# A change to a kernel

A Trainium2 kernel in raw Bass. Each change is traced through the code before it is run; then its result is given, and at the end why.

## The inputs

From the reference program:

~~~python
D_MODEL = 1024
BATCH = 1
SEQ = 512
DEPTH = 2
DEC_BATCH = 8
DEC_SEQ = 8
PAST_LEN = 4096
PAGE_SIZE = 128
R_HEADS = 6
R_DK = 64
R_DV = 64
G_HEADS = 6
G_DK = 32
G_DV = 64
G_RANK = 16
G_NORMALIZER = 16.0
M_HEADS = 4
M_DK = 64
M_DV = 64
CONV_W = 4
R_W = R_HEADS * R_DV
G_W = G_HEADS * G_DV
M_W = M_HEADS * M_DV
D_MIX = R_W + G_W + M_W
X_HEADS = 4
X_HD = D_MODEL // X_HEADS
N_MEM = 256
D_FF = int(math.ceil(8 * D_MODEL / 3 / 256)) * 256
CHUNK = 128
EPS = 1e-6
ROPE_BASE = 10000.0
IN_SIZES = (R_HEADS * R_DK, R_HEADS * R_DK, R_W, R_W,
            G_HEADS * G_DK, G_HEADS * G_DK, G_W, G_W, G_RANK,
            2 * M_HEADS * M_DK, M_W, M_W, M_HEADS, M_HEADS)
D_IN = sum(IN_SIZES)
SPLIT_POINTS = tuple(int(v) for v in np.cumsum(IN_SIZES)[:-1])
kernel_name = 'hybrid_ret_gla_mlstm_step'
~~~

The reference program's inputs, by name, type and shape:

~~~text
x_prompt: float32 [1, 512, 1024]
x_sample: float32 [8, 8, 1024]
state_ret: float32 [2, 8, 6, 64, 64]
state_gla: float32 [2, 8, 6, 32, 64]
state_mlstm_C: float32 [2, 8, 4, 64, 64]
state_mlstm_n: float32 [2, 8, 4, 64]
state_mlstm_m: float32 [2, 8, 4]
state_mlstm_conv: float32 [2, 8, 3, 512]
cache_mem_k: float32 [2, 8, 256, 4, 256]
cache_mem_v: float32 [2, 8, 256, 4, 256]
mem_prompt: float32 [1, 256, 1024]
g_mix: float32 [2, 1024]
w_in: float32 [2, 1024, 3736]
w_ga2: float32 [2, 16, 192]
b_ga: float32 [2, 192]
conv_w: float32 [2, 4, 512]
conv_b: float32 [2, 512]
b_i: float32 [2, 4]
b_f: float32 [2, 4]
g_ret: float32 [2, 384]
g_gla: float32 [2, 384]
g_mlstm: float32 [2, 256]
w_out: float32 [2, 1024, 1024]
g_xattn: float32 [2, 1024]
g_mem: float32 [2, 1024]
w_xq: float32 [2, 1024, 1024]
w_xk: float32 [2, 1024, 1024]
w_xv: float32 [2, 1024, 1024]
w_xo: float32 [2, 1024, 1024]
g_ffn: float32 [2, 1024]
w_gate: float32 [2, 1024, 2816]
w_up: float32 [2, 1024, 2816]
w_down: float32 [2, 2816, 1024]
g_final: float32 [1024]
~~~

## The kernel

This version passes the check below. Parts that the changes do not touch are left out, as marked.

~~~python
import math
from contextlib import ExitStack
import numpy as np
import concourse.bass as bass
from concourse import mybir
from concourse.alu_op_type import AluOpType as ALU
D = 1024
SEQ, DEC_B, DEC_S, PAST = 512, 8, 8, 4096
NS = DEC_B * DEC_S
NT = SEQ + NS
HALF = NT // 2
DEPTH = 2
KB = D // 128
# ... lines 14 to 17 left out
CH = 128
NC = SEQ // CH
PAIRS = 8
Z_PAIRS = (3, 0, 2)
EPS = 1e-6
GROUPS = ((0, 3), (3, 3), (6, 2))
VW = 768 + 4 * 65
STEPS = [(c, g) for c in range(NC + 1) for g in range(3)]
# ... lines 26 to 32 left out
SCORE_BANK, KEY_BANK, LAST_BANK = (0, 6), (4, 5), (2, 3)
# ... lines 34 to 49 left out
COL = {"kd": 0, "kds": 6, "half": 12, "batch": 14, "cd": 22, "cds": 25, "final": 28, "bd4": 36}
NCOL = 40
# ... lines 52 to 54 left out
PER = {
    "split_done": 122,
    "unit_done": 122,     "kv_used": 8, "const_loaded": 64, "masks_loaded": 96, "kdg_ready": 2, "mem_loaded": 16, "vecs_loaded": 16, "xt_loaded": 16, "mem_used": 16,
# ... lines 58 to 60 left out
    "m_stored": 16, "kmem_loaded": 32, "y_stored": 16,
    "wh_ready": 122, "sq_ready": 24, "sq_used": 24, "stat_done": 3, "rs_var": 3, "rs_sqrt": 3,
    "rs_ready": 3, "rtok_done": 1, "rtok_ready": 1, "xh_ready": 24, "xl_ready": 24, "gemm_evac": 106,
    "v_evac": 10, "v_ones": 1, "rope_done": 6, "conv_sum": 4, "conv_out": 4, "conv_saved": 2,
# ... lines 65 to 71 stand in the diff
    "oh_ready": 8, "ol_ready": 8, "as_done": 4, "nmx_ready": 4, "p_exp": 4, "pn_ready": 4, "pt_done": 4,
# ... lines 73 to 79 stand in the diff
    return (CH * c, CH) if c < NC else (SEQ, NS)
class Signal:
    def __init__(self, nc, ctx, name, base=0):
        self.sem = ctx.enter_context(nc.semaphore(name))
        self.name, self.base, self.per, self.count = name, base, PER.get(name, 0), 0
    def tick(self, n=1):
        self.count += n
        return n
    def at(self, layer, k=None):
        return self.base + (self.count if k is None else layer * self.per + k)
def build(nc, t, o):
    ctx = ExitStack()
    with ctx:
        def sig(name, base=0):
            return Signal(nc, ctx, name, base)
# ... lines 95 to 99 left out
        def place(name, shape, at, dt=f32):
            return nc.alloc_sbuf_tensor_at(name, shape, dt, offset=at)
# ... lines 102 to 104 left out
        r_x = region(4 * KB * NT)
# ... lines 106 to 109 left out
        r_xh, r_xl = region(4 * KB * NT), region(4 * KB * NT)
        XH, XL = place("XH", [128, KB, NT], r_xh, f32r), place("XL", [128, KB, NT], r_xl, f32r)
# ... lines 112 to 122 left out
        r_q, r_k, r_g, r_v = region(18432), region(18432), region(18432), region(4 * 5 * VW)
        QT, KT = place("QT", [128, PAIRS, NT], r_q), place("KT", [128, PAIRS, NT], r_k)
        GT, V = place("GT", [128, PAIRS, NT], r_g), place("V", [128, NC + 1, VW], r_v)
# ... lines 126 to 137 left out
        IDENT, ONES = sb("IDENT", [128, 128]), sb("ONES", [128, 128])
# ... lines 139 to 143 left out
        VECS, COLS = sb("VECS", [128, 64]), sb("COLS", [128, NCOL])
# ... lines 145 to 147 left out
        ST = sb("ST", [128, PAIRS, 130])
        r_mix = region(12288)
        SMX = place("SMX", [128, 2, 768], r_mix)
        KTT = place("KTT", [128, 2, 384], r_mix + 6144)
# ... lines 152 to 155 left out
        SW = place("SW", [128, 2, NT], r_mix + 6912)
        r_e = region(9216)
        COS, SIN = place("COS", [128, NT], r_e), place("SIN", [128, NT], r_e + 2304)
# ... lines 159 to 167 stand in the diff
            [r_g + 4096 * i for i in range(4)] + [r_v + 4096 * i for i in range(5)] + [r_mix + 8192]
            + [r_xh + 4096 * i for i in range(4)])]
        FT = place("FT", [128, 4, NT], r_e)
# ... lines 171 to 174 left out
        KG = place("KG", [128, 3, 4, 128], r_kk)
        QB = place("QB", [128, 2, 3, 288], r_kk)
# ... lines 177 to 187 left out
        PS = ctx.enter_context(nc.psum_tensor("PS", [128, 8 * 512], f32))
        def bank(b, lo=0, n=512):
            return PS[:, 512 * b + lo:512 * b + lo + n]
        def heads_of(grp, c):
            return (2 * GROUPS[grp][1], CH) if c < NC else (GROUPS[grp][1], 2 * NS)
        def halves(pair):
            return PS[:, 1024 * pair:1024 * pair + 1024].rearrange("p (h x) -> p h x", h=2)[:, :, 0:HALF]
        def two(ap):
            return ap.rearrange("p (h x) -> p h x", h=2)
        def exponents(par, c):
            if c < NC:
                return bank(SCORE_BANK[par] + 1).rearrange("p (h i) -> p h i", h=4)
            return bank(7, 0, 256)[0:NS].rearrange("p (h i) -> p h i", h=4)
        def output_bank(s):
            return SCORE_BANK[s % 2] + 1 if STEPS[s][0] < NC else LAST_BANK[s % 2]
        def back_place(s):
            if s < 3 * NC - 2:
                return SCORE_BANK[(s + 2) % 2], 0
# ... lines 206 to 211 stand in the diff
            if STEPS[s][0] < NC:
                return KEY_BANK[s % 2]
            return (0, 1, 4)[p] if STEPS[s][1] < 2 else (6, 5, 4)[p]
# ... lines 215 to 217 left out
        def spread(ap, shape, *axes):
            for a in axes:
                ap = ap.unsqueeze(a)
            return ap.broadcast_to(shape)
# ... lines 222 to 232 left out
        mem_used = sig("mem_used")
# ... lines 234 to 293 left out
        gdexp_ready = sig("gdexp_ready")
        gk_diff = sig("gk_diff")
        gk_exp = sig("gk_exp")
# ... lines 297 to 303 stand in the diff
        wi_done = sig("wi_done")
        wi_used = sig("wi_used")
        enm_done = sig("enm_done")
# ... lines 307 to 310 left out
        ma_done = sig("ma_done")
# ... lines 312 to 315 left out
        mb_done = sig("mb_done")
# ... lines 317 to 323 left out
        st_done = sig("st_done")
# ... lines 325 to 352 left out
        swap_done = [sig(f"swap_done{i}") for i in range(2)]
        dve_step = sig("dve_step")
        act_step = sig("act_step")
# ... lines 356 to 362 stand in the diff
                sp.dma_start(XT[:, 2 * i:2 * i + 2, :], t["x"][:, 2 * i:2 * i + 2, :]).then_inc(x_loaded[i].sem, 16)
            sp.dma_start(VECS[:, 0:NVEC], t["vecs"][0]).then_inc(vecs_loaded.sem, 16)
            for l in range(DEPTH):
# ... lines 366 to 380 left out
                def own_values_out(b):
                    r = slice(DEC_S * b, DEC_S * b + DEC_S)
                    sp.dma_start(diag.ap()[r, 0:12, b, :],
                                 V[r, NC, 0:768].rearrange("t (h v) -> t h v", h=12)).then_inc(diag_stored.sem, 16)
                    sp.dma_start(diag.ap()[r, 12:16, b, :],
                                 V[r, NC, 768:VW].rearrange("t (h v) -> t h v", h=4)[:, :, 0:64]).then_inc(diag_stored.sem, 16)
                def own_values_in(pair):
                    loaded = vb_loaded[1 if 3 <= pair < 6 else 0]
                    sp.dma_start(VB[pair][:, :, :, :], diag.ap()[:, 2 * pair:2 * pair + 2, :, :]).then_inc(loaded.sem, 16)
# ... lines 390 to 461 left out
                for n in range(6, MEM_UNITS):
                    sp.wait_ge(mem_used.sem, mem_used.at(l, n - 3))
# ... lines 464 to 470 left out
                sp.wait_ge(mb_done.sem, mb_done.at(l, 9))
                sp.wait_ge(diag_stored.sem, diag_stored.at(l, 256))
                sp.dma_start(SCG[:, :, :, :], t["sc"][l, :, 3:6]).then_inc(scg_loaded.sem, 16)
# ... lines 474 to 485 stand in the diff
                sp.dma_start(o["mem_v"][l], VOUT[:, :, :]).then_inc(vout_stored.sem, 16)
# ... lines 487 to 492 stand in the diff
                                      prompt_state(0, 6, 64, half)).then_inc(st_stored.sem, 16)
                    sp.dma_start(o["p_st"][l, 64 * half:64 * half + 64, 6:8, 0:65],
                                      prompt_state(6, 2, 65, half)).then_inc(st_stored.sem, 16)
                sp.wait_ge(mb_done.sem, mb_done.at(l, 13))
                own_values_in(6)
                own_values_in(7)
                sp.wait_ge(st_done.sem, st_done.at(l, 13))
                sp.dma_start(o["s_st"][l, :, 0:3], SC[:, :, :, :]).then_inc(sc_stored.sem, 16)
                sp.wait_ge(mb_done.sem, mb_done.at(l, 14))
                sp.dma_start(XT[:, :, :], t["x"] if l == 0 else o["y"]).then_inc(xt_loaded.sem, 16)
                units("out", "w_out", 3, 5)
                sp.wait_ge(st_done.sem, st_done.at(l, 14))
                sp.dma_start(o["s_st"][l, :, 3:6], SCG[:, :, :, :]).then_inc(sc_stored.sem, 16)
                sp.wait_ge(st_done.sem, st_done.at(l, 15))
# ... lines 507 to 515 left out
                sp.wait_ge(gated.sem, gated.at(l, len(STEPS)))
# ... lines 517 to 547 left out
        def _(pe):
            def mm(out, lhsT, rhs, start, stop):
                return nc.tensor.matmul(out, lhsT=lhsT, rhs=rhs, start=start, stop=stop)
# ... lines 551 to 556 left out
            for l in range(DEPTH):
# ... lines 558 to 640 left out
                for pp in range(2):
# ... lines 642 to 645 left out
                    last.then_inc(wi_done.sem, 1)
                pe.wait_ge(enm_ready.sem, enm_ready.at(l, 1))
# ... lines 648 to 652 left out
                last.then_inc(enm_done.sem, 1)
# ... lines 654 to 658 left out
                def memory_keys(b):
# ... lines 660 to 665 left out
                    last.then_inc(mem_used.sem, 1)
                def memory_values(n):
# ... lines 668 to 677 left out
                    last.then_inc(mem_used.sem, 1)
# ... lines 679 to 682 left out
                pe.wait_ge(wi_used.sem, wi_used.at(l, 2))
# ... lines 684 to 687 left out
                def scores(s):
                    c, grp = STEPS[s]
                    p0, n = GROUPS[grp]
                    t0, L = chunk_of(c)
                    q = SCORE_BANK[s % 2]
                    if s >= 2:
# ... lines 694 to 701 stand in the diff
                        pe.wait_ge(pre_done.sem, pre_done.at(l, 2 * c + 2 if c < NC else 2 * c + 1))
                        if c == NC:
# ... lines 704 to 716 stand in the diff
                                k = KGS[r, p, :] if grp == 1 else KT[r, p0 + p, t0:t0 + L]
                                b, at = own_scores(grp, e)
                                mm(bank(b, at + 64 * p, L)[0:L], k, QT[r, p0 + p, t0:t0 + L], True, True)
                def keys(s):
                    c, grp = STEPS[s]
                    p0, n = GROUPS[grp]
                    t0, L = chunk_of(c)
                    if grp == 1:
                        pe.wait_ge(kdg_ready.sem, kdg_ready.at(l, 1 if c == 0 else 2))
                    if 2 <= s < 3 * NC + 2:
                        pe.wait_ge(st_done.sem, st_done.at(l, s - 1))
                    kb, at = key_place(s)
                    for p in range(n):
                        src = KDG[:, p, t0:t0 + L] if grp == 1 else KT[:, p0 + p, t0:t0 + L]
                        last = nc.tensor.transpose(bank(kb, at + 128 * p, 128)[0:L], src, IDENT[:, :])
                    last.then_inc(ma_done.sem, 1)
                def outputs(s):
                    c, grp = STEPS[s]
                    p0, n = GROUPS[grp]
                    t0, L = chunk_of(c)
# ... lines 737 to 742 stand in the diff
                        for e in range(2):
                            vcol = 128 * (p0 + p) + 64 * e if grp < 2 else 768 + 130 * p + 65 * e
# ... lines 745 to 753 stand in the diff
                    p0, n = GROUPS[grp]
                    ob, par = output_bank(s), s % 2
                    W = 65 if grp == 2 else 64
# ... lines 757 to 764 left out
                    sm = SMX[0:NS, par, 0:256 * n].rearrange("p (q e i) -> p q e i", q=n, e=2)
                    for p in range(n):
# ... lines 767 to 772 left out
                        for e in range(2):
                            vcol = 128 * (p0 + p) + 64 * e if grp < 2 else 768 + 130 * p + 65 * e
# ... lines 775 to 778 left out
                    if grp >= 1:
                        pe.wait_ge(st_done.sem, st_done.at(l, 3 * NC + grp))
# ... lines 781 to 787 left out
                    last.then_inc(mb_done.sem, 1)
                def back(s):
# ... lines 790 to 796 left out
                    elif s == 3 * NC:
                        pe.wait_ge(sm_ready.sem, sm_ready.at(l, len(STEPS)))
# ... lines 799 to 972 left out
        def _(pool):
            nc.gpsimd.memset(ZERO[:, :], 0.0).then_inc(diag_zero.sem, 1)
            for l in range(DEPTH):
# ... lines 976 to 984 left out
                for s, (c, grp) in enumerate(STEPS):
# ... lines 986 to 988 left out
                    par = 6 * (s % 2)
# ... lines 990 to 1002 left out
        def _(act):
            def do(out, in_, func, **kw):
                return nc.scalar.activation(out, in_, func, **kw)
# ... lines 1006 to 1008 left out
            for l in range(DEPTH):
# ... lines 1010 to 1089 left out
                do(R1[:, :], FM[:, :], ACT.Abs).then_inc(act_step.sem, act_step.tick())
                upper("v", 7)
                act.wait_ge(act_step.sem, act_step.at(l))
                do(R1[:, :], R1[:, :], ACT.Exp, scale=-1.0).then_inc(act_step.sem, act_step.tick())
                act.wait_ge(act_step.sem, act_step.at(l))
                do(R1[:, :], R1[:, :], ACT.Ln, bias=1.0).then_inc(f_exp.sem, 1)
                act.wait_ge(w_diff.sem, w_diff.at(l, 1))
                do(R2[:, :], R2[:, :], ACT.Exp).then_inc(w_ready.sem, 1)
                act.wait_ge(mout_ready.sem, mout_ready.at(l, 1))
                do(IM[:, :], IM[:, :], ACT.Exp).then_inc(enm_ready.sem, 1)
                evacuate_v(1)
                def memory_key_copy(b):
                    stored = kout_stored[b % 2]
                    act.wait_ge(mem_used.sem, mem_used.at(l, b + 1))
                    act.wait_ge(stored.sem, stored.at(l, 16 * (b // 2)))
                    do(KOUT[:, b % 2, :], bank(LAST_BANK[b % 2], 0, NMEM), ACT.Copy).then_inc(mk_out.sem, 1)
                def memory_value_copy(ch):
                    act.wait_ge(mem_used.sem, mem_used.at(l, 12 + 4 * ch))
# ... lines 1108 to 1118 left out
                do(GA[:, :, :], GA[:, :, :], ACT.Exp, scale=-1.0).then_inc(act_step.sem, act_step.tick())
                act.wait_ge(act_step.sem, act_step.at(l))
# ... lines 1121 to 1123 left out
                do(small("gcd", 36), small("gend", 36), ACT.Exp, scale=1.0 / 16).then_inc(act_step.sem, act_step.tick())
                do(KGS[:, :, :], GB[:, :, SEQ:NT], ACT.Exp, scale=-1.0 / 16).then_inc(act_step.sem, act_step.tick())
                do(GA[:, :, :], GB[:, :, :], ACT.Exp, scale=1.0 / 16).then_inc(gexp_ready.sem, 1)
                memory_key_copy(1)
                act.wait_ge(gdiff_ready.sem, gdiff_ready.at(l, 1))
# ... lines 1129 to 1152 stand in the diff
                        do(XH[:, p, :], GT[:, p, :], ACT.Copy).then_inc(oh_ready.sem, 1)
                decay_keys(1)
# ... lines 1155 to 1167 stand in the diff
                        act.wait_ge(dm_ready.sem, dm_ready.at(l, c + 1))
                        d = SMX[0:L, i % 2, 0:512].rearrange("p (q i) -> p q i", q=4)[:, :, 0:L]
                        do(d, d, ACT.Exp).then_inc(dexp_ready.sem, 1)
                    if i == len(STEPS):
                        outputs_upper(0, 3)
                    if i >= 1:
                        s = i - 1
                        n, L = heads_of(STEPS[s][1], STEPS[s][0])
                        w = 64 * n
# ... lines 1177 to 1182 stand in the diff
                outputs_upper(6, 8)
                act.wait_ge(sc_stored.sem, sc_stored.at(l, 48))
                next_norm(1, "xattn", "out")
                root(1)
                def sample_exp(h):
                    act.wait_ge(xmx_ready.sem, xmx_ready.at(l, h + 1))
                    for st in range(2):
                        last = do(SS[:, h, st, :], bank(4 + h, NMEM * st, NMEM), ACT.Exp, scale=1.0 / 16,
                                  bias=small("mxs", 1, 2 * h + st), accum_out=small("sums", 1, 2 * h + st))
                    last.then_inc(xexp_ready.sem, 1)
                def prompt_exp(tc):
# ... lines 1194 to 1196 left out
                    for h in range(4):
                        at = 4 * (tc % 2) + h
                        last = do(PX[:, tc % 2, h, :], bank(2 * (tc % 2) + h // 2, 256 * (h % 2), 256), ACT.Exp,
                                  scale=1.0 / 16, bias=small("mx", 1, at), accum_out=small("sum", 1, at))
# ... lines 1201 to 1207 left out
                def prompt_upper(b):
                    act.wait_ge(pv_done.sem, pv_done.at(l, b + 1))
                    do(XH[:, b, 0:SEQ], bank(b % 4), ACT.Copy).then_inc(ah_ready.sem, 1)
# ... lines 1211 to 1275 left out
        def _(dve):
# ... lines 1277 to 1284 left out
            for l in range(DEPTH):
# ... lines 1286 to 1383 left out
                for b in range(IN_BLOCKS):
# ... lines 1385 to 1397 left out
                    elif b < 18:
# ... lines 1399 to 1402 left out
                        ps = bank(2 * r + 1, SEQ - HALF, NS).rearrange("p (b t) -> p b t", b=DEC_B)
                        last = tt(US[:, j, :, 3:11], ps, rs, ALU.mult)
                    else:
                        dst, scale = (QT, 32 ** -0.5) if b % 2 == 0 else (KT, 1.0)
# ... lines 1407 to 1449 left out
                ts(KT[:, 6:8, :], KT[:, 6:8, :], 0.125, None, ALU.mult).then_inc(conv_scaled.sem, 1)
# ... lines 1451 to 1457 left out
                dve.wait_ge(gate_ready.sem, gate_ready.at(l, PAIRS))
                ts(FM[:, :], FM[:, :], BIF[:, 1:2], None, ALU.add).then_inc(dve_step.sem, dve_step.tick())
                dve.wait_ge(dve_step.sem, dve_step.at(l))
                ts(IM[:, :], IM[:, :], BIF[:, 0:1], None, ALU.add).then_inc(f_ready.sem, 1)
# ... lines 1462 to 1464 left out
                V_.tensor_tensor_scan(R2[:, :], MRESET[:, :], FM[:, :], 0.0, ALU.mult, ALU.add).then_inc(dve_step.sem, dve_step.tick())
# ... lines 1466 to 1474 left out
                V_.tensor_tensor_scan(R1[:, :], MNEG[:, :], IM[:, :], 0.0, ALU.add, ALU.max).then_inc(dve_step.sem, dve_step.tick())
# ... lines 1476 to 1483 left out
                ts(R2[:, 0:CH], R1[:, 0:CH], -1.0, None, ALU.mult).then_inc(dve_step.sem, dve_step.tick())
                for c in range(1, NC):
                    ts(R2[:, CH * c:CH * c + CH], R1[:, CH * c:CH * c + CH], -1.0, R1[:, CH * c - 1:CH * c],
                            ALU.mult, ALU.add).then_inc(dve_step.sem, dve_step.tick())
                tt(R2[:, SEQ:NT].rearrange("p (b t) -> p b t", b=DEC_B),
                                    spread(M0[:, :], [4, DEC_B, DEC_S], 2),
# ... lines 1490 to 1495 stand in the diff
                dve.wait_ge(dve_step.sem, dve_step.at(l))
                V_.memset(ROWS[32:36, :], 1.0).then_inc(dve_step.sem, dve_step.tick())
                V_.tensor_copy(ROWS[0:4, :], FM[:, :]).then_inc(dve_step.sem, dve_step.tick())
                ts(ROWS[64:68, :], R1[:, :], -1.0, None, ALU.mult).then_inc(dve_step.sem, dve_step.tick())
                V_.tensor_copy(RHS[0:4, :, :], spread(COLS[0:4, COL["bd4"]:COL["bd4"] + 4], [4, 4, 128], 2)).then_inc(dve_step.sem, dve_step.tick())
                dve.wait_ge(masks_loaded.sem, 6 * 16)
                for p in range(3):
                    tt(QI[:, p, 0:SEQ].rearrange("p (c i) -> p c i", c=NC),
                            QT[:, p, 0:SEQ].rearrange("p (c i) -> p c i", c=NC),
                            spread(QD[:, p, :], [128, NC, CH], 1), ALU.mult).then_inc(dve_step.sem, dve_step.tick())
                    last = tt(QI[:, p, SEQ:NT].rearrange("p (b i) -> p b i", b=DEC_B),
                              QT[:, p, SEQ:NT].rearrange("p (b i) -> p b i", b=DEC_B),
# ... lines 1508 to 1511 left out
                for pp in range(2):
                    dve.wait_ge(wi_done.sem, wi_done.at(l, pp + 1))
                    b0 = (6, 0)[pp]
                    wi = PS[:, 512 * b0:512 * b0 + 1024].rearrange("p (h x) -> p h x", h=2)
                    tt(two(QI[:, 6 + pp, :]), wi[:, :, 0:HALF], two(QT[:, 6 + pp, :]), ALU.mult).then_inc(dve_step.sem, dve_step.tick())
# ... lines 1517 to 1521 left out
                    V_.tensor_copy(
                        small("mscale", 8, 12 * pp + NC),
                        wi[:, 1, at:at + NS].rearrange("p (b t) -> p b t", b=DEC_B)[:, :, 7]).then_inc(wi_used.sem, 1)
                dve.wait_ge(enm_done.sem, enm_done.at(l, 1))
# ... lines 1526 to 1531 left out
                for p in range(3):
                    V_.tensor_tensor_scan(GB[:, p, :], GRESET[:, :], ZB[:, p, :], 0.0, ALU.mult, ALU.add).then_inc(dve_step.sem, dve_step.tick())
# ... lines 1534 to 1539 left out
                V_.tensor_copy(gend[:, :, 0:NC], chunks[:, :, :, CH - 1]).then_inc(dve_step.sem, dve_step.tick())
# ... lines 1541 to 1576 left out
                def before_end(s):
# ... lines 1578 to 1580 left out
                    t0, L = chunk_of(c)
# ... lines 1582 to 1597 left out
                V_.tensor_copy(QT[:, 3:6, SEQ:NT], QI[:, 3:6, SEQ:NT]).then_inc(dve_step.sem, dve_step.tick())
                stt(KGS[:, :, :], KGS[:, :, :], CAP, KT[:, 3:6, SEQ:NT], ALU.min, ALU.mult).then_inc(dve_step.sem, dve_step.tick())
                V_.memset(V[:, :, 768:VW].rearrange("p c (h v) -> p c h v", h=4)[:, :, :, 64:65], 1.0).then_inc(v_ones.sem, 1)
                dve.wait_ge(gdexp_ready.sem, gdexp_ready.at(l, 1))
                tt(QT[:, 3:6, 0:SEQ], QT[:, 3:6, 0:SEQ], ZD[:, :, :], ALU.mult).then_inc(g_ready.sem, 1)
                before_end(1)
                def decayed_keys(start, stop):
                    dve.wait_ge(gk_exp.sem, gk_exp.at(l, 1))
                    tt(KDG[:, :, start:stop], KDG[:, :, start:stop], KT[:, 3:6, start:stop], ALU.mult).then_inc(kdg_ready.sem, 1)
                decayed_keys(0, CH)
                def mask_scores(s, meanwhile):
                    c, grp = STEPS[s]
                    p0, n = GROUPS[grp]
                    L, q, par = chunk_of(c)[1], SCORE_BANK[s % 2], s % 2
                    kb, ka = key_place(s)
                    sm = SMX[0:L, par, 0:256 * n].rearrange("p (h i) -> p h i", i=CH)[:, :, 0:L]
                    kt = KTT[0:L, par, 0:128 * n]
                    if s >= 2:
                        dve.wait_ge(mb_done.sem, mb_done.at(l, s - 1))
                        dve.wait_ge(ss_ready.sem, ss_ready.at(l, s - 1))
                        dve.wait_ge(st_done.sem, st_done.at(l, s - 1))
                    if grp == 2:
                        dve.wait_ge(d_ready.sem, d_ready.at(l, c + 1))
                        if c == NC:
                            dve.wait_ge(ma_done.sem, ma_done.at(l, s + 1))
                        d = SMX[0:L, par, 0:512].rearrange("p (q i) -> p q i", q=4)[:, :, 0:L]
                        mask = (NMASK if c < NC else NMASKS)[0:L, 0:L]
                        stt(d, exponents(par, c), 0.0,
                                               spread(mask, [L, 4, L], 1), ALU.min, ALU.add).then_inc(dm_ready.sem, 1)
                        meanwhile()
                        dve.wait_ge(dexp_ready.sem, dexp_ready.at(l, c + 1))
                    dve.wait_ge(ma_done.sem, ma_done.at(l, s + 1))
                    head = [L, n, 2, 64]
                    if grp == 2:
# ... lines 1632 to 1634 left out
                        else:
                            V_.tensor_reduce(small("wk", 4)[0:L], d.rearrange("p q (b t) -> p q b t", b=DEC_B)[:, :, :, 7],
                                                AX.X, ALU.add).then_inc(dve_step.sem, dve_step.tick())
                            dve.wait_ge(dve_step.sem, dve_step.at(l))
                            wk = small("wk", 4)[0:L].rearrange("p (q e) -> p q e", e=2).unsqueeze(3)
                        tt(kt.rearrange("p (q e d) -> p q e d", q=n, e=2), keys, wk.broadcast_to(head), ALU.mult).then_inc(dve_step.sem, dve_step.tick())
                        dve.wait_ge(dve_step.sem, dve_step.at(l))
                    else:
                        keys = bank(kb, ka, 384)[0:L]
                        if grp == 0:
                            kd = COLS[0:L, COL["kd" if c < NC else "kds"]:COL["kd" if c < NC else "kds"] + 6]
                            tt(kt.rearrange("p (h d) -> p h d", h=6), keys.rearrange("p (h d) -> p h d", h=6),
# ... lines 1647 to 1661 stand in the diff
                                return x.rearrange("p (q e) i -> p q e i", e=2)[:, :, e, :]
                            b, at = own_scores(grp, e)
                            last = tt(of_head(sm), bank(b, at, 64 * n)[0:L].rearrange("p (q i) -> p q i", q=n),
# ... lines 1665 to 1667 left out
                    if grp == 0 and c == NC:
                        last.then_inc(dve_step.sem, dve_step.tick())
                        dve.wait_ge(dve_step.sem, dve_step.at(l))
                        last = tt(sm, sm, spread(CMASKS[:, :], [L, 2 * n, L], 1), ALU.mult)
# ... lines 1672 to 1674 left out
                def take_outputs(s):
                    c, grp = STEPS[s]
                    ob, par = output_bank(s), s % 2
                    n, L = heads_of(grp, c)
                    dve.wait_ge(mb_done.sem, mb_done.at(l, s + 1))
                    if s >= 2:
                        dve.wait_ge(mx_done.sem, mx_done.at(l, s - 1))
                    if grp < 2:
                        V_.tensor_copy(OC[0:L, par, 0:64 * n], bank(ob, 0, 64 * n)[0:L]).then_inc(oc_ready.sem, 1)
                    else:
# ... lines 1685 to 1693 left out
                        tt(OC[0:L, par, 0:64 * n].rearrange("p (h v) -> p h v", h=n), od[:, :, 0:64],
                                              spread(den, [L, n, 64], 2), ALU.mult).then_inc(oc_ready.sem, 1)
                def update_state(s):
                    c, grp = STEPS[s]
                    p0, n = GROUPS[grp]
                    par = s % 2
# ... lines 1700 to 1720 stand in the diff
                    if grp == 0:
                        for p in range(n):
                            last = stt(SC[:, p, :, :].rearrange("p b v -> p (b v)"), SC[:, p, :, :].rearrange("p b v -> p (b v)"),
                                       COLS[:, COL["cds"] + p:COL["cds"] + p + 1], bank(update_bank(s, p)), ALU.mult, ALU.add)
                            if p < n - 1:
                                last.then_inc(dve_step.sem, dve_step.tick())
                    elif grp == 1:
                        cd = small("gcd", 36).rearrange("p (q c) -> p q c", q=3)[:, :, NC:NC + DEC_B]
                        tt(SCG[:, :, :, :], SCG[:, :, :, :], spread(cd, [128, 3, DEC_B, 64], 3), ALU.mult).then_inc(dve_step.sem, dve_step.tick())
                        dve.wait_ge(dve_step.sem, dve_step.at(l))
                        for p in range(n):
                            last = tt(SCG[:, p, :, :], bank(update_bank(s, p)).rearrange("p (b v) -> p b v", b=DEC_B), SCG[:, p, :, :],
# ... lines 1733 to 1735 left out
                    else:
                        cd = small("mscale", 24).rearrange("p (q c) -> p q c", q=2)[:, :, NC:NC + DEC_B]
                        tt(SCM[:, :, :, :], SCM[:, :, :, :], spread(cd, [128, 2, DEC_B, 65], 3), ALU.mult).then_inc(dve_step.sem, dve_step.tick())
                        dve.wait_ge(dve_step.sem, dve_step.at(l))
                        for p in range(n):
                            tt(SCM[:, p, :, 0:64], bank(update_bank(s, p)).rearrange("p (b v) -> p b v", b=DEC_B),
                                    SCM[:, p, :, 0:64], ALU.add).then_inc(dve_step.sem, dve_step.tick())
                        last = tt(SCM[:, :, :, 64], bank(update_bank(s, 2), 0, 16).rearrange("p (q b) -> p q b", q=2),
                                  SCM[:, :, :, 64], ALU.add)
                    last.then_inc(st_done.sem, 1)
                def clear_own_queries():
                    dve.wait_ge(ma_done.sem, ma_done.at(l, 3 * NC - 1))
                    V_.memset(QB[:, :, :, :], 0.0).then_inc(dve_step.sem, dve_step.tick())
                    dve.wait_ge(dve_step.sem, dve_step.at(l))
                def place_own_queries(grp):
                    p0, n = GROUPS[grp]
                    if grp == 2:
                        dve.wait_ge(mb_done.sem, mb_done.at(l, 3 * NC + 1))
                    for h in range(2):
                        own = QB[:, grp % 2, 0:n, 128 * h:128 * h + 160].rearrange("p q (j s) -> p q j s", s=40)[:, :, :, 0:8]
# ... lines 1756 to 1760 left out
                def gate(s):
# ... lines 1762 to 1764 left out
                    p0, n = GROUPS[grp]
                    t0, L = chunk_of(c)
# ... lines 1767 to 1769 left out
                    ps = bank(bk, at, w * n).rearrange("p (q i) -> p q i", q=n)
# ... lines 1771 to 1894 left out
                for h in range(4):
                    dve.wait_ge(xh2_ready.sem, xh2_ready.at(l, h + 1))
                    own = XH[:, 2 * h:2 * h + 2, SEQ:NT].rearrange("p d (s t) -> p d s t", t=DEC_S)
# ... lines 1898 to 1948 left out
def constants():
# ... lines 1950 to 1961 left out
    own = (si >= sj) & (si // DEC_S == sj // DEC_S)
# ... lines 1963 to 1991 left out
def kernel(**inputs):
# ... lines 1993 to 2018 left out
    both = np.concatenate([a["state_ret"], gla], 2)
# ... lines 2020 to 2033 left out
    data = {
        "x": x.T.reshape(KB, 128, NT).transpose(1, 0, 2),
        "mem": a["mem_prompt"][0].T.reshape(KB, 128, NMEM).transpose(1, 0, 2),
        "w_xk": column_units(a["w_xk"]), "w_xv": row_units(a["w_xv"]), "w_in": column_units(w_in),
        "w_v": row_units(np.concatenate([vr, vg, vm], 2)), "w_out": column_units(a["w_out"]),
        "w_xq": column_units(a["w_xq"]), "w_xo": column_units(a["w_xo"]),
# ... lines 2040 to 2077 left out
~~~

## The check

Each version is built for the chip and then run in the instruction-level simulator with its race detector on. The run must end, and the outputs must be finite and agree with the reference within bounds. A version can fail by a data race, a semaphore race, a deadlock, NaN or inf, wrong values, a read of memory that it has not written, or a refusal by the build. The simulator fills memory that was never written with NaN and refuses most reads of bytes that still belong to an earlier tile.

## Change 1, to the kernel above

~~~diff
--- before.py
+++ after.py
@@ -65,7 +65,7 @@
     "gate_sig": 8, "gate_ready": 8, "hist_used": 1, "z_done": 3, "za_ready": 3, "zb_ready": 3, "ga_ready": 1,
     "m_ready": 1, "r_ready": 1, "conv_scaled": 1, "gscan_ready": 1, "gexp_ready": 1, "gdiff_ready": 1,
     "gdexp_ready": 1, "gk_diff": 1, "gk_exp": 1, "g_ready": 1, "f_ready": 1, "f_exp": 1,
-    "qe_ready": 12, "w_diff": 1, "w_ready": 1, "enm_ready": 1, "wi_done": 2, "wi_used": 2, "enm_done": 1,
+    "sd_ready": 9, "w_diff": 1, "w_ready": 1, "enm_ready": 1, "wi_done": 2, "wi_used": 2, "enm_done": 1,
     "mout_ready": 1, "pre_sub": 4, "pre_exp": 4, "pre_done": 9, "ma_done": 15, "d_ready": 5, "dm_ready": 5,
     "dexp_ready": 5, "sm_ready": 15, "mb_done": 15, "oc_ready": 15, "sqo_ready": 15, "ss_ready": 15,
     "pw_ready": 15, "on_ready": 15, "mx_done": 15, "gated": 15, "st_done": 15, "qb_ready": 3,
@@ -73,7 +73,7 @@
     "pt_ready": 4, "pv_done": 8, "ah_ready": 8, "al_ready": 8, "xs_out": 4, "qz_ready": 2, "xt_done": 4,
     "xmx_ready": 4, "xexp_ready": 4, "xp_done": 4, "xpt_ready": 4, "xh2_ready": 4,
     "xl2_ready": 4, "x_read": 14, "gu_s": 22, "gu_h": 22, "hh_ready": 22, "hl_ready": 22, "fin_ready": 9, "qz_zero": 1,  "swap_done0": 192, "swap_done1": 192,
-    "dve_step": 217, "act_step": 5, "pool_step": 15,
+    "dve_step": 217, "act_step": 4, "pool_step": 15,
 }
 PER.update({f"piece_loaded{i}": 16 * (KV_AT.count(i) + MEM_AT.count(i)) for i in range(KV_SLOTS)})
 def chunk_of(c):
@@ -159,9 +159,9 @@
         GRESET, MRESET = place("GRESET", [128, NT], r_e + 4608), place("MRESET", [4, NT], r_e + 6912)
         MNEG, W2 = place("MNEG", [4, NT], r_e), place("W2", [16, 384], r_e + 2304)
         VB = [place(f"VB{i}", [64, 2, DEC_B, 64], at) for i, at in enumerate(
-            (r_v + 6144, r_e, r_e + 4096, r_xl, r_x, r_x + 4096, r_v + 6144, r_e))]
+            (r_v + 6144, r_e, r_x, r_xl, r_x + 4096, r_x + 8192, r_v + 6144, r_e))]
+        SCP = place("SCP", [128, PAIRS, 65], r_e + 6912)
         SS = place("SS", [128, 4, 2, NMEM], r_e)
-        QE = place("QE", [128, 2, 3, 2, CH], r_e)
         QZ = place("QZ", [128, KB, DEC_B, 32], r_mix)
         PTS = place("PTS", [128, 4, 4, 128], r_kk)
         KV = [place(f"KV{i}", [128, 1024], at) for i, at in enumerate(
@@ -206,6 +206,10 @@
             return ((3, 0), (2, 256), (7, 0), (7, 192), (7, 384))[s - 3 * NC + 2]
         def key_place(s):
             return (KEY_BANK[s % 2], 0) if s < 3 * NC + 2 else (7, 256)
+        def scores_place(s, e):
+            if STEPS[s][1] < 2:
+                return SCORE_BANK[s % 2] + e, 0
+            return ((SCORE_BANK[s % 2], 0), (KEY_BANK[s % 2], 256))[e]
         def own_scores(grp, e):
             return ((e, 0), (6 + e, 0), (6 - e, 0))[grp]
         def update_bank(s, p):
@@ -297,7 +301,7 @@
         g_ready = sig("g_ready")
         f_ready = sig("f_ready")
         f_exp = sig("f_exp")
-        qe_ready = sig("qe_ready")
+        sd_ready = sig("sd_ready")
         w_diff = sig("w_diff")
         w_ready = sig("w_ready")
         enm_ready = sig("enm_ready")
@@ -356,7 +360,7 @@
         pool_step = sig("pool_step")
         block = ctx.enter_context(nc.Block())
         def prompt_state(p0, n, w, half):
-            return ST[64 * half:64 * half + 64, p0:p0 + n, w * half:w * half + w]
+            return SCP[64 * half:64 * half + 64, p0:p0 + n, 0:w]
         @block.sync
         def _(sp):
             def tokens_in(i):
@@ -474,12 +478,10 @@
                 own_values_in(0)
                 sp.wait_ge(pre_sub.sem, pre_sub.at(l, 4))
                 own_values_in(3)
-                sp.wait_ge(ma_done.sem, ma_done.at(l, 12))
                 own_values_in(1)
+                sp.wait_ge(mem_used.sem, mem_used.at(l, 16))
                 own_values_in(2)
-                sp.wait_ge(mem_used.sem, mem_used.at(l, 16))
                 own_values_in(4)
-                own_values_in(5)
                 sp.wait_ge(mb_done.sem, mb_done.at(l, 12))
                 sp.dma_start(SCM[:, :, :, :], t["scm"][l]).then_inc(scm_loaded.sem, 16)
                 sp.wait_ge(mv_out.sem, mv_out.at(l, 2))
@@ -487,6 +489,7 @@
                 for stored in kout_stored:
                     sp.wait_ge(stored.sem, stored.at(l, 64))
                 sp.wait_ge(vout_stored.sem, vout_stored.at(l, 16))
+                own_values_in(5)
                 sp.wait_ge(st_done.sem, st_done.at(l, 3 * NC))
                 for half in range(2):
                     sp.dma_start(o["p_st"][l, 64 * half:64 * half + 64, 0:6, 0:64],
@@ -694,8 +697,8 @@
                         pe.wait_ge(oc_ready.sem, oc_ready.at(l, min(s - 1, 12)))
                     if s >= 4:
                         pe.wait_ge(gated.sem, gated.at(l, s - 3))
-                    if c < NC:
-                        pe.wait_ge(qe_ready.sem, qe_ready.at(l, s + 1))
+                    if grp == 2 and 2 <= s < 3 * NC:
+                        pe.wait_ge(st_done.sem, st_done.at(l, s - 1))
                     if grp == 1 and c < NC:
                         pe.wait_ge(pre_done.sem, pre_done.at(l, 2 * c + 1))
                     elif grp == 2:
@@ -704,13 +707,19 @@
                             pe.wait_ge(sm_ready.sem, sm_ready.at(l, s))
                         mm(exponents(s % 2, c), ROWS[0:36, t0:t0 + L], RHS[0:36, :, 0:L], True, True).then_inc(d_ready.sem, 1)
                     for p in range(n):
-                        both = bank(q + p // 2, 256 * (p % 2), 256).rearrange("p (e i) -> p e i", e=2)
                         if grp == 1 and c < NC:
                             for i in range(4):
-                                w = slice(32 * i, 32 * i + 32)
-                                mm(both[:, :, w], KG[:, p, i, :], QE[:, s % 2, p, :, w], True, True)
+                                for e in range(2):
+                                    r = slice(64 * e, 64 * e + 64)
+                                    b, at = scores_place(s, e)
+                                    mm(bank(b, at + CH * p + 32 * i, 32), KG[r, p, i, :],
+                                       QT[r, p0 + p, t0 + 32 * i:t0 + 32 * i + 32], True, True)
                         elif c < NC:
-                            mm(both, KT[:, p0 + p, t0:t0 + L], QE[:, s % 2, p, :, :], True, True)
+                            for e in range(2):
+                                r = slice(64 * e, 64 * e + 64)
+                                b, at = scores_place(s, e)
+                                mm(bank(b, at + CH * p, CH), KT[r, p0 + p, t0:t0 + L], QT[r, p0 + p, t0:t0 + L],
+                                   True, True)
                         else:
                             for e in range(2):
                                 r = slice(64 * e, 64 * e + 64)
@@ -737,6 +746,8 @@
                     ob, par = output_bank(s), s % 2
                     W = 65 if grp == 2 else 64
                     pe.wait_ge(sm_ready.sem, sm_ready.at(l, s + 1))
+                    if c >= 1:
+                        pe.wait_ge(sd_ready.sem, sd_ready.at(l, s - 2))
                     sm = SMX[:, par, 0:256 * n].rearrange("p (q e i) -> p q e i", q=n, e=2)
                     for p in range(n):
                         mm(bank(ob, 2 * W * p, 2 * W), QI[:, p0 + p, t0:t0 + L], ST[:, p0 + p, 0:2 * W], True, False)
@@ -745,9 +756,11 @@
                             mm(bank(ob, 2 * W * p + W * e, W)[0:L], sm[0:L, p, e, 0:L],
                                V[0:L, c, vcol:vcol + W], False, e == 1)
                     for p in range(n):
-                        vcol = 128 * (p0 + p) if grp < 2 else 768 + 130 * p
-                        last = mm(bank(update_bank(s, p), 2 * W * p, 2 * W), KTT[:, par, 128 * p:128 * p + 128],
-                                  V[:, c, vcol:vcol + 2 * W], True, True)
+                        for e in range(2):
+                            vcol = 128 * (p0 + p) + 64 * e if grp < 2 else 768 + 130 * p + 65 * e
+                            r = slice(64 * e, 64 * e + 64)
+                            last = mm(bank(update_bank(s, p), W * p, W)[r], KTT[:, par, 128 * p + 64 * e:128 * p + 64 * e + 64],
+                                      V[:, c, vcol:vcol + W], True, True)
                     last.then_inc(mb_done.sem, 1)
                 def own_outputs(s):
                     grp = STEPS[s][1]
@@ -1129,24 +1142,21 @@
                 do(ZD[:, :, :], ZD[:, :, :], ACT.Exp, scale=1.0 / 16).then_inc(gdexp_ready.sem, 1)
                 act.wait_ge(gk_diff.sem, gk_diff.at(l, 1))
                 do(KDG[:, :, :], KDG[:, :, :], ACT.Exp, scale=1.0 / 16).then_inc(gk_exp.sem, 1)
-                do(QE[:, :, :, :, :].rearrange("p a q e i -> p (a q e) i"), spread(IDENT[:, :], [128, 12, CH], 1),
-                   ACT.Copy, scale=0.0).then_inc(act_step.sem, act_step.tick())
                 memory_key_copy(2)
                 memory_key_copy(3)
                 def decay_keys(s):
                     if s < len(STEPS) and STEPS[s][1] == 1 and STEPS[s][0] < NC:
                         act.wait_ge(pre_sub.sem, pre_sub.at(l, STEPS[s][0] + 1))
                         do(KG[:, :, :, :], KG[:, :, :, :], ACT.Exp, scale=1.0 / 16).then_inc(pre_exp.sem, 1)
-                def queries_apart(s):
-                    if s < 3 * NC:
-                        c, grp = STEPS[s]
-                        p0, n = GROUPS[grp]
-                        if s >= 2:
-                            act.wait_ge(ma_done.sem, ma_done.at(l, s - 1))
-                        for e in range(2):
-                            r = slice(64 * e, 64 * e + 64)
-                            last = do(QE[r, s % 2, 0:n, e, :], QT[r, p0:p0 + n, CH * c:CH * c + CH], ACT.Copy)
-                        last.then_inc(qe_ready.sem, 1)
+                def state_apart(s):
+                    p0, n = GROUPS[STEPS[s][1]]
+                    W = 65 if STEPS[s][1] == 2 else 64
+                    act.wait_ge(st_done.sem, st_done.at(l, s + 1))
+                    act.wait_ge(mb_done.sem, mb_done.at(l, s + 1))
+                    for half in range(2):
+                        r = slice(64 * half, 64 * half + 64)
+                        last = do(ST[r, p0:p0 + n, W * half:W * half + W], SCP[r, p0:p0 + n, 0:W], ACT.Copy)
+                    last.then_inc(sd_ready.sem, 1)
                 def outputs_upper(start, stop):
                     act.wait_ge(gated.sem, gated.at(l, 3 * NC + start // 3 + 1))
                     for p in range(start, stop):
@@ -1155,13 +1165,11 @@
                 act.wait_ge(act_step.sem, act_step.at(l))
                 act.wait_ge(g_ready.sem, g_ready.at(l, 1))
                 memory_key_copy(4)
-                queries_apart(0)
                 for i in range(len(STEPS) + 1):
                     if 2 <= i < 5:
                         memory_key_copy(3 + i)
                     elif i == 8 or i == 12:
                         memory_value_copy(i // 4 - 2)
-                    queries_apart(i + 1)
                     if i < len(STEPS) and STEPS[i][1] == 2:
                         c = STEPS[i][0]
                         L = chunk_of(c)[1]
@@ -1177,6 +1185,8 @@
                         act.wait_ge(oc_ready.sem, oc_ready.at(l, s + 1))
                         do(KTT[0:L, s % 2, 0:w], OC[0:L, s % 2, 0:w], ACT.Square).then_inc(sqo_ready.sem, 1)
                     decay_keys(i + 3)
+                    if 2 <= i <= 3 * NC - 2:
+                        state_apart(i - 2)
                     if 3 * NC <= i < 3 * NC + SPLIT_SLOTS:
                         upper("out", i - 3 * NC)
                 outputs_upper(3, 6)
@@ -1490,6 +1500,7 @@
                                     R1[:, SEQ:NT].rearrange("p (b t) -> p b t", b=DEC_B), ALU.subtract).then_inc(w_diff.sem, 1)
                 dve.wait_ge(st_stored.sem, st_stored.at(l, 0))
                 V_.memset(ST[:, :, :], 0.0).then_inc(dve_step.sem, dve_step.tick())
+                V_.memset(SCP[:, :, :], 0.0).then_inc(dve_step.sem, dve_step.tick())
                 dve.wait_ge(unit_done.sem, unit_done.at(l, U0["v"] + 8))
                 V_.memset(ROWS[0:36, :], 0.0).then_inc(dve_step.sem, dve_step.tick())
                 V_.memset(RHS[:, :, :], 0.0).then_inc(dve_step.sem, dve_step.tick())
@@ -1647,15 +1658,23 @@
                                     spread(kd, [L, 6, 64], 2), ALU.mult).then_inc(dve_step.sem, dve_step.tick())
                         else:
                             V_.tensor_copy(kt, keys).then_inc(dve_step.sem, dve_step.tick())
-                    ps = PS[0:L, 512 * q:512 * q + 256 * n].rearrange("p (h i) -> p h i", i=CH)[:, :, 0:L]
                     if grp == 0:
                         m = RD[0:L, :, 0:L]
                     elif grp == 1:
                         m = spread((CMASK if c < NC else CMASKS)[0:L, 0:L], [L, 2 * n, L], 1)
                     else:
                         m = sm
-                    if c < NC:
-                        last = tt(sm, ps, m, ALU.mult)
+                    if c < NC and grp < 2:
+                        ps = PS[:, 512 * q:512 * q + 1024].rearrange("p (e x) -> p e x", e=2)[:, :, 0:CH * n]
+                        last = tt(sm.rearrange("p (q e) i -> p q e i", e=2), ps.rearrange("p e (q i) -> p q e i", q=n),
+                                  m.rearrange("p (q e) i -> p q e i", e=2), ALU.mult)
+                    elif c < NC:
+                        for e in range(2):
+                            b, at = scores_place(s, e)
+                            own = sm.rearrange("p (q e) i -> p q e i", e=2)[:, :, e, :]
+                            last = tt(own, bank(b, at, CH * n).rearrange("p (q i) -> p q i", q=n), own, ALU.mult)
+                            if e == 0:
+                                last.then_inc(dve_step.sem, dve_step.tick())
                     else:
                         for e in range(2):
                             def of_head(x):
@@ -1700,21 +1719,19 @@
                     W = 65 if grp == 2 else 64
                     dve.wait_ge(st_done.sem, st_done.at(l, s))
                     if c < NC:
-                        st = ST[:, p0:p0 + n, 0:2 * W]
-                        u = bank(update_bank(s, 0), 0, 2 * W * n).rearrange("p (q e v) -> p q e v", q=n, e=2)
-                        tmp = SMX[:, par, 0:2 * W * n]
-                        tt(tmp.rearrange("p (q e v) -> p q e v", q=n, e=2), u,
-                                COLS[:, COL["half"]:COL["half"] + 2].unsqueeze(1).unsqueeze(3).broadcast_to([128, n, 2, W]),
-                                ALU.mult).then_inc(dve_step.sem, dve_step.tick())
+                        st = SCP[:, p0:p0 + n, 0:W]
+                        u = bank(update_bank(s, 0), 0, W * n).rearrange("p (q v) -> p q v", q=n)
+                        if c >= 1:
+                            dve.wait_ge(sd_ready.sem, sd_ready.at(l, s - 2))
                         if grp == 0:
                             cd = COLS[:, COL["cd"]:COL["cd"] + 3]
                         elif grp == 1:
                             cd = small("gcd", 36).rearrange("p (q c) -> p q c", q=3)[:, :, c]
                         else:
                             cd = small("mscale", 24).rearrange("p (q c) -> p q c", q=2)[:, :, c]
-                        tt(st, st, spread(cd, [128, n, 2 * W], 2), ALU.mult).then_inc(dve_step.sem, dve_step.tick())
+                        tt(st, st, spread(cd, [128, n, W], 2), ALU.mult).then_inc(dve_step.sem, dve_step.tick())
                         dve.wait_ge(dve_step.sem, dve_step.at(l))
-                        tt(st, st, tmp.rearrange("p (q v) -> p q v", q=n), ALU.add).then_inc(st_done.sem, 1)
+                        tt(st, u, st, ALU.add).then_inc(st_done.sem, 1)
                         return
                     loaded = (sc_loaded, scg_loaded, scm_loaded)[grp]
                     dve.wait_ge(loaded.sem, loaded.at(l, 16))
~~~

### Trace

1. Hunks in order.
- PER: `qe_ready` 12 becomes `sd_ready` 9; `act_step` 5 becomes 4.
- Places: VB2, VB4, VB5 move to r_x, r_x+4096, r_x+8192. SCP is new at r_e+6912. QE goes.
- `scores_place`: new score addresses. The `sd_ready` signal replaces `qe_ready`. `prompt_state` reads SCP.
- SP: the `ma_done` 12 wait goes; pair 2 follows `mem_used` 16; pair 5 follows the kout and vout waits.
- PE scores: the `qe_ready` wait goes, `st_done` is awaited for group 2, and operands are 64-row halves of KT/KG and QT.
- PE outputs: wait `sd_ready`; update matmuls per head.
- ACT: QE clear and `queries_apart` go; `state_apart` is new.
- DVE: SCP memset, new score reads in `mask_scores`, compact `update_state`.

2. Are the 64-row matmuls legal and placed apart? Groups 0 and 1 send e=0 to bank q columns 0..383 and e=1 to bank q+1. Group 2 sends e=0 to bank q 0..255 and e=1 to KEY_BANK 256..511, while exponents hold q+1 and the transposes take KEY_BANK 0..255. The Trainium skill's PSUM page forbids two row tiles in one bank at once. e=0 and e=1 never share a bank here; the exponents (rows 0..35) use a third. The K=128 transposes occupy both row groups. Placement holds.

3. Does `True` at every start destroy results? `first_mm` clears bits, not data, and every score or update product is one complete matmul. Update heads write partitions 0..63 and 64..127, separate quadrants. No partial sum is lost.

4. Who protects KEY_BANK's upper half? At s=2 PE waits `st_done.at(l, 1)`, so update_state(0), last reader of bank 4, is done; s=5 waits 4; s=11 waits 10. DVE reads the e=1 scores after `ma_done.at(l, s + 1)`. PE's update into that bank waits `sm_ready.at(l, s + 1)`, attached after the e=1 product. Since `keys(s)` already had the same `st_done` wait, and scores already need `oc_ready` s-1, no new circular need appears.

5. QT without `qe_ready`: who orders its writers? For s=0, `pe.wait_ge(wi_used.sem, wi_used.at(l, 2))` follows DVE work that reads finished QT. For s=1, `pre_done` 1 comes from `before_end(1)`, placed after the `g_ready` product writing QT 3:6; its body is left out, but the name and counts (2c+1) fit. s=2 waits `pre_done` 2, and QT 6:8 was already read for QI. DVE is strict FIFO, so a later increment covers those writes.

6. Mask views. `ps` is [128, 2, 384], turned to p q e i with strides 128, 512, 1; `sm` (q e) matches p=0..2, e=0..1. Three free dimensions fit the forms used beside it. In group 2, `own` is [128, 2, 128] against bank columns 0..255: equal shapes, one PSUM input. The two halves are disjoint, so the e=0 result needs no wait before e=1.

7. State arithmetic. KTT columns 128p+64e feed partitions 64e..; V column 128(p0+p)+64e or 768+130p+65e is the same head. The result is at W*p, at most 192 columns. `u` reads `0, W * n` as (q v), which matches SCP [128, n, W]. `tt(st, u, st)` follows a `dve_step` wait after the decay. Off-diagonal ST blocks stay zero from the memset, and `state_apart` writes only the diagonal ones.

8. `sd_ready` counts. i runs 2..10, so s is 0..8: nine, as PER says. outputs(3) waits 1 (step 0), outputs(7) waits 5 (step 4), outputs(11) waits 9 (step 8): each is the same group one chunk earlier. c=0 uses zeros. update_state(s) waits the same number before overwriting SCP. ST is not overwritten under PE because `state_apart` waits `mb_done.at(l, s + 1)`.

9. Can this close a cycle? outputs(s) needs ACT iteration s-1, which waits `oc_ready` s-1 (step s-2), then possibly `pre_sub` for step s+2. When s+2 is group 1, s is group 2, and the passing ACT order already ran that decay before step s's exponential. So DVE issues that subtraction before its `dexp_ready` wait, ahead of needing outputs(s). Memory copies at iteration s-1 formerly gated scores(s), earlier than outputs(s). That cycle is not there.

10. `act_step` 4 against visible ticks: `at(l)` without k uses the running count, not PER, so the constant is inert; `dve_step` likewise.

11. VB moves. Pair 2 at r_x lands after `mem_used` 16, as old pair 4 did; pair 4 at r_x+4096 as old pair 5 did. Pair 5 at 8192 waits for the staged outputs to be stored; what stood there is left out. Its waits are `mb_done` 12, `mv_out` 2 (ACT i=12) and stores, none needing step 13. XT reload waits `mb_done` 14, past pairs 2, 4, 5. Pair 1 at r_e no longer meets QE; COS, SIN, MNEG and W2 are used well before `pre_sub` 4.

12. SCP bytes: 8·65·4 = 2080, so r_e+6912..8992 inside 9216. GRESET ends at 6912. MRESET shares the bytes, but its scan into R2 precedes the memset on DVE. VB1 and VB7 end at r_e+4096. The first write is the memset, before any read.

13. Who keeps SS (r_e..8192) and FT off SCP while `p_st` is stored? The visible `st_stored` wait is the next layer's memset, after SS and FT are written. ACT, SS's writer, first waits `sc_stored` 48, for stores issued later on SP. The DMA page says completion is not FIFO per issuing engine, but a later descriptor's completion on one ring implies earlier reads finished. Both stores have outer sizes 64 and 128, hence k=16, the same rings. The SCP reads are therefore done. Whether the race detector credits this, or a left-out line waits `st_stored`, is not visible.

14. Other removed order: memory banks 2 and 3 against ACT copies. The copy at i=12 lay beyond the last `qe_ready` wait anyway, so explicit waits must exist at least there; those for the key copies are left out.

15. Weighing: no certain fault was found. The riskiest new access is the SCP store against the SS write, closed by `act.wait_ge(sc_stored.sem, sc_stored.at(l, 48))` through ring read order. The version is expected to pass; a reported data race there is the main alternative.

Verdict before the run: it passes the check (chance of passing: 73 in 100).

### Result

The version passed the check. It also gave the right result on a Trainium2 chip.

## Why change 1 passed

A near version read memory that it had not written, or went out of bounds:

~~~text
RuntimeError: Attempt to read data for sbuf tensor GRESET_112 (id: 69) accessed memory that's potentially conflicting with
  - SCP_124 (line 101, 
~~~

From that version to this one:

~~~diff
--- before.py
+++ after.py
@@ -161,5 +161,5 @@
         VB = [place(f"VB{i}", [64, 2, DEC_B, 64], at) for i, at in enumerate(
             (r_v + 6144, r_e, r_x, r_xl, r_x + 4096, r_x + 8192, r_v + 6144, r_e))]
-        SCP = place("SCP", [128, PAIRS, 65], r_e + 4096)
+        SCP = place("SCP", [128, PAIRS, 65], r_e + 6912)
         SS = place("SS", [128, 4, 2, NMEM], r_e)
         QZ = place("QZ", [128, KB, DEC_B, 32], r_mix)
@@ -1722,5 +1722,5 @@
                         st = SCP[:, p0:p0 + n, 0:W]
                         u = bank(update_bank(s, 0), 0, W * n).rearrange("p (q v) -> p q v", q=n)
-                        if c >= 2:
+                        if c >= 1:
                             dve.wait_ge(sd_ready.sem, sd_ready.at(l, s - 2))
                         if grp == 0:
~~~

The easiest place to break is SCP's address, since r_e still holds scan masks when `V_.memset(SCP[:, :, :], 0.0)` runs. SCP takes 8 · 65 · 4 = 2080 bytes. At `r_e + 6912` it covers 6912 to 8992. GRESET takes 4608 to 6912, so the two only touch. SCP does overlap MRESET (6912 to 9216), but `V_.tensor_tensor_scan(R2[:, :], MRESET[:, :], ...)` stands before the memset on the same engine.

The near version put SCP at `r_e + 4096`, bytes 4096 to 6176. That covers the first 1568 bytes of GRESET. The scan `V_.tensor_tensor_scan(GB[:, p, :], GRESET[:, :], ...)` comes after the memset, so it would read a mask that SCP had replaced. The message names exactly GRESET and SCP. The rule, from the message and the check above, is that the simulator refuses most reads of bytes since taken by another tensor.

The near version also had `if c >= 2:` before the `sd_ready` wait in `update_state`. The present `c >= 1` directly orders ACT's read of SCP in `state_apart(0)` to `state_apart(2)` before the updates of steps 3 to 5. The message does not speak of this; the old guard with SCP at 6912 is not run.

The trace in hindsight. The forecast was right. Step 6 gives the group 2 columns as 0..255, which holds only for e=0: `scores_place` puts e=1 at 256..511, as step 2 says, and the shapes are equal all the same. Step 12 decided it: SCP spans 6912 to 8992, GRESET ends at 6912, and the MRESET scan precedes the memset. It did not name the later GRESET scans, though its address sum closes them. Step 8 recounts correctly: i from 2 to 10 gives nine `sd_ready` increments, and steps 3, 7 and 11 wait for 1, 5 and 9. The simulator pass settles step 13's doubt only for the race detector; the overlap of SCP with SS and FT rests on `sc_stored` 48 and read order within a ring, or on an unprinted wait. Steps 5 (the `before_end` body), 11 (the early users of r_e and the bytes at r_x+8192) and 14 (the memory copy waits) leaned on left-out lines.

To carry over. When a new buffer is placed over a shared region and cleared early, add up its byte span and check every overlapped tensor for a read issued after that clear.
